# A change to a kernel

A Trainium2 kernel in raw Bass. Each change is traced through the code before it is run; then its result is given, and at the end why.

## The inputs

From the reference program:

~~~python
D_MODEL = 1024
BATCH = 1
SEQ = 512
DEPTH = 1
HG_HEADS = 4
HG_HEAD_K = 128
HG_HEAD_V = 128
HG_KEY = HG_HEADS * HG_HEAD_K
HG_VAL = HG_HEADS * HG_HEAD_V
GLA_HEADS = 4
GLA_HEAD_K = 64
GLA_HEAD_V = 128
GLA_KEY = GLA_HEADS * GLA_HEAD_K
GLA_VAL = GLA_HEADS * GLA_HEAD_V
GLA_GATE_RANK = 16
GLA_GATE_NORMALIZER = 16.0
MIX_WIDTH = HG_VAL + GLA_VAL
IN_SPLITS = (HG_KEY, HG_KEY, HG_VAL, HG_VAL, GLA_KEY, GLA_KEY, GLA_VAL, GLA_GATE_RANK, GLA_VAL)
IN_WIDTH = sum(IN_SPLITS)
CHUNK = 64
PEER_HEADS = 8
PEER_N_KEYS = 128
PEER_N_EXPERTS = PEER_N_KEYS * PEER_N_KEYS
PEER_QUERY_DIM = 256
PEER_HALF = PEER_QUERY_DIM // 2
PEER_TOPK = 16
PEER_BLOCK = 128
EPS = 1e-6
D_MIX = D_MODEL
HEAD_DIM = 64
RET_WIDTH = D_MIX // 2
SB_WIDTH = D_MIX - RET_WIDTH
N_RET_HEADS = RET_WIDTH // HEAD_DIM
N_SB_HEADS = SB_WIDTH // HEAD_DIM
RET_CHUNK = 128
SB_BLOCK = 128
ROPE_BASE = 10000.0
IN_COLS = 4 * RET_WIDTH + 3 * SB_WIDTH
N_KEYS = 128
N_EXPERTS = N_KEYS * N_KEYS
def setup_inputs(seed=0):
    out = dict(first_inputs(seed))
    for name, value in second_inputs(seed + 1).items():
        if name != "x":
            out[name + "_2"] = value
    return out
def setup_inputs(seed=0):
    import zlib
    import numpy as np
    out = dict(_drawn_inputs(seed))
    spreads = {}
    factors = {'hg_lower_logits': 3.486,
     'hg_norm_g': 2.736,
     'sb_q_gain_2': 2.977,
     'sb_k_gain_2': 3.081,
     'gla_norm_g': 3.164,
     'norm2_g': 2.691}
    for name, (base, spread) in spreads.items():
        noise = np.random.default_rng([zlib.crc32(name.encode()), seed]).standard_normal(out[name].shape)
        drawn = base * np.exp(spread * noise) if base else spread * noise
        out[name] = __import__('jax').numpy.asarray(drawn.astype(out[name].dtype))
    for name, factor in factors.items():
        out[name] = (out[name] * factor).astype(out[name].dtype)
    return out
~~~

## The kernel

This version passes the check below. Parts that the changes do not touch are left out, as marked.

~~~python
from contextlib import ExitStack
import numpy as np
import concourse.bass as bass
from concourse import mybir
F32 = mybir.dt.float32
BF16 = mybir.dt.bfloat16
U32 = mybir.dt.uint32
I32 = mybir.dt.int32
ALU = mybir.AluOpType
ACT = mybir.ActivationFunctionType
AX_X = mybir.AxisListType.X
P = 128
D = 1024
KC = D // P
SEQ = 512
NT = SEQ // P
SEC = 512
CHUNK = 64
# ... lines 19 to 25 stand in the diff
QUARTERS = 4
QA = NKEY // QUARTERS
UV = 4
BATCH = 4
# ... lines 30 to 37 stand in the diff
NEG = -3.0e38
TWO_PI = 6.283185307179586
ROUND = 12582912.0
def constants():
# ... lines 42 to 48 left out
    return {
# ... lines 50 to 55 left out
        "c_freq": np.broadcast_to((10000.0 ** (-np.arange(32) / 32)).astype(np.float32), (P, 32)).copy(),
        "c_keys": np.broadcast_to(np.arange(P, dtype=np.float32), (P, P)).copy(),
# ... lines 58 to 81 stand in the diff
def unit(n):
    if n in (0, 4 * GROUPS - 1):
        return ("u", 0) if n == 0 else ("v", 2 * GROUPS - 1)
# ... lines 85 to 87 left out
        self.eng, self.sem, self.n = eng, sem, 0
# ... lines 89 to 93 left out
class Seen:
    def __init__(self, eng):
        self.eng, self.n = eng, {}
    def next(self, sem, by=1):
        self.n[sem.name] = self.n.get(sem.name, 0) + by
        self.eng.wait_ge(sem, self.n[sem.name])
def build(nc, a, out, mod_dram, x_dram, two_pi):
    with ExitStack() as ctx:
        def sb(name, cols, dt=F32):
            return ctx.enter_context(nc.sbuf_tensor(name, [P, cols], dt))[:, :]
        def sem(name):
            return ctx.enter_context(nc.semaphore(name))
        psum = ctx.enter_context(nc.psum_tensor("psum", [P, 8 * 512], F32))[:, :]
        ps = [psum[:, n * 512:(n + 1) * 512] for n in range(8)]
        x = sb("x", NT * D).rearrange("p (t d) -> p t d", t=NT)
        hn = sb("hn", NT * D).rearrange("p (t d) -> p t d", t=NT)
        hT_ = sb("hT", NT * D)
        hT = hT_.rearrange("p (k n) -> p k n", k=KC)
        w_ = sb("w", 2 * KC * SEC)
        wsec = [w_[:, s * KC * SEC:(s + 1) * KC * SEC].rearrange("p (k n) -> p k n", k=KC) for s in range(2)]
        big = sb("big", 64 * 256)
        modm = sb("mod", 6 * D)
# ... lines 116 to 122 left out
        def part(base, at_kib, kib, dt=F32):
            v = base[:, int(at_kib * 256):int((at_kib + kib) * 256)]
            return v if dt == F32 else v.bitcast(dt)
# ... lines 126 to 142 left out
        keysT = part(big, 32, 8).rearrange("p (m n) -> p m n", m=16)
        qst = [part(big, 40 + 2 * b, 2) for b in range(2)]
# ... lines 145 to 168 stand in the diff
        hot = [part(x_, 8 + 3 * b, 3, BF16).rearrange("p (r a t) -> p r a t", r=3, a=QA) for b in range(2)]
        hot_one = part(x_, 14, 1, BF16).rearrange("p (a t) -> p a t", a=QA)
        key_rows = part(x_, 15, 1, BF16).rearrange("p (a t) -> p a t", a=QA)
        rest = part(x_, 14, 1)
        idx = part(tmp, 4, 1, U32)
        g_part_ = part(tmp, 5, 1.5, BF16)
        g_part = g_part_.rearrange("p (r t) -> p r t", r=3)
        gate = part(tmp, 6.5, 2)
# ... lines 177 to 196 left out
        iota = small[:, 240:256]
        ss = small[:, 0:32]
        var = small[:, 32:64]
        std = small[:, 64:96]
        rs = small[:, 96:128]
        nt_ = small[:, 128:160]
        a8, g8, c8 = [[small[:, n + RING * b:n + RING * (b + 1)] for b in range(2)] for n in (160, 168, 176)]
        ccol = sb("ccol", 64)
        lb = sb("lb", 64)
        lb3 = lb[:, 0:24].rearrange("p (r h) -> p r h", r=6)
        bg = lb[:, 32:34]
# ... lines 208 to 214 stand in the diff
        y_dense = [psum[:, n * D:(n + 1) * D] for n in range(len(DENSE))]
        sticks = lev_[:, 0:3 * P].rearrange("p (m n) -> p m n", m=3)
# ... lines 217 to 237 left out
        dve_to_act = sem("dve_to_act")
# ... lines 239 to 249 left out
        low_done = sem("low_rank_done")
        low_copied = sem("low_rank_copied")
# ... lines 252 to 259 stand in the diff
        ada_copied = sem("modulation_copied")
# ... lines 261 to 271 left out
        picks_turned = sem("dense_picks_turned")
        picks_copied = sem("dense_picks_copied")
        x_stored, x_back = sem("x_stored"), sem("x_back")
        ub_in = [sem(f"u_block_landed{b}") for b in range(UV)]
        vb_in = [sem(f"v_block_landed{b}") for b in range(UV)]
        blk_done, blk_gelu = sem("block_multiplied"), sem("block_gelu_ready")
        blk_ready, blk_summed = sem("block_weighed"), sem("block_summed")
        hit_ready, ga_ready = sem("second_keys_spread"), sem("first_keys_spread")
        hit_by_vector = sem("second_keys_spread_by_vector")
        ga_used, ga_copied = sem("gates_multiplied"), sem("gates_copied")
# ... lines 282 to 292 left out
        before = [sum(outputs[:n]) for n in range(len(order) + 1)]
# ... lines 294 to 299 left out
        def _(sp):
# ... lines 301 to 308 left out
            def first_block(layer, e):
                at = layer * NKEY + e
                if e >= UV:
                    sp.wait_ge(blk_done, at - UV + 1)
                sp.dma_start(ub[e % UV], layer_uT[layer][:, e * D:(e + 1) * D].rearrange("p (k n) -> p k n", k=KC))\
                    .then_inc(ub_in[e % UV], 16)
            def second_block(layer, e):
                at = layer * NKEY + e
                if e >= UV:
                    sp.wait_ge(blk_summed, at - UV + 1)
                sp.dma_start(vb[e % UV], layer_v[layer][e * P:(e + 1) * P, :]).then_inc(vb_in[e % UV], 16)
            def set_x_aside(layer):
                sp.wait_ge(src_ready, 12 if layer == 0 else 40)
# ... lines 322 to 334 stand in the diff
                        for n, t in enumerate(DENSE):
# ... lines 336 to 342 left out
            sp.dma_start(iota, a["c_iota"]).then_inc(cst_in, 16)
            sp.dma_start(keyno, a["c_keys"]).then_inc(cst_in, 16)
# ... lines 345 to 355 left out
            def modulation(n):
                if n:
                    sp.wait_ge(ada_done, n)
                sp.dma_start(ada_b[n // NH], a["ada_b_2"][None, n * SEC:(n + 1) * SEC]).then_inc(ada_row_in, 16)
                if ada_at[n] + 2 < 25:
                    load_section(ada_at[n] + 2)
                sp.wait_ge(ada_copied, n + 1)
                sp.dma_start(mod_dram[:, n * SEC:(n + 1) * SEC], mod_row[n // NH]).then_inc(ada_stored, 16)
# ... lines 364 to 369 left out
            sp.wait_ge(ada_stored, 16 * NH)
            sp.dma_start(keysT, layer_keys[0].rearrange("d (m n) -> d m n", m=16)).then_inc(keys_in, 16)
            sp.dma_start(rows[:, 2, :], a["norm_f_g"].partition_broadcast(P)).then_inc(keys_in, 16)
# ... lines 373 to 379 stand in the diff
                load_section(n)
            for n in range(NH, 12):
                modulation(n)
            expert_blocks(0)
            sp.wait_ge(blk_summed, NKEY)
            sp.dma_start(modm[:, 0:2 * D], mod_dram[0, 0:2 * D].partition_broadcast(P)).then_inc(first_in, 16)
            sp.dma_start(rows[:, 0, :], a["norm1_gain_2"].partition_broadcast(P)).then_inc(first_in, 16)
            sp.wait_ge(v_free, len(GATHERED) * SLOTS)
            load_section(25)
            load_section(26)
            sp.dma_start(modm[:, 2 * D:5 * D], mod_dram[0, 2 * D:5 * D].partition_broadcast(P)).then_inc(mod_in, 16)
# ... lines 391 to 400 left out
            for h in range(8):
                if h >= 2:
                    sp.wait_ge(wt_ready, NT * (h - 1))
                else:
                    sp.wait_ge(blk_ready, NKEY)
# ... lines 406 to 410 left out
            for n in range(34, 38):
# ... lines 412 to 418 stand in the diff
            for t in range(NT):
# ... lines 420 to 423 left out
        def _(pe):
# ... lines 425 to 491 left out
            def first_product(layer, e):
                at = layer * NKEY + e
                pe.wait_ge(ub_in[e % UV], 16 * (at // UV + 1))
                if e >= 2:
                    pe.wait_ge(blk_gelu, at - 1)
                for k in range(KC):
                    last = nc.tensor.matmul(ps[4 + e % 2][:, 0:ND], ub[e % UV][:, k, :], hT[:, k, ND:SEQ],
                                            start=k == 0, stop=k == KC - 1)
                last.then_inc(blk_done, 1)
            def second_product(layer, e):
                at = layer * NKEY + e
                pe.wait_ge(vb_in[e % UV], 16 * (at // UV + 1))
# ... lines 504 to 515 stand in the diff
                m = (layer * QUARTERS + q) * WIDES + n // 4
                if by_scalar(q, n):
                    pe.wait_ge(hit_ready, scalar_batches(layer, q, n + 1))
                else:
                    pe.wait_ge(hit_by_vector, vector_batches(layer, q, n + 1))
                if n % 4 == 0:
                    pe.wait_ge(ga_ready, m + 1)
                    if q == 0 and n < 8:
                        pe.wait_ge(picks_copied, len(DENSE) * (layer + 1))
                    else:
                        pe.wait_ge(ga_copied, m - 1)
                for j in range(BATCH):
                    t = n % 4 * BATCH + j
                    for r in range(3):
                        last = nc.tensor.matmul(ps[6 + n // 4 % 2][:, t * QA:(t + 1) * QA], hits[n % HITS][:, j * P:(j + 1) * P],
                                                hot[n // 4 % 2][:, r, :, t], start=r == 0, stop=r == 2)
                last.then_inc(ga_used, 1)
            def dense_experts(layer):
                if layer == 0:
# ... lines 535 to 547 stand in the diff
            transpose_tokens()
# ... lines 549 to 594 left out
            def modulation(n):
                if n in (0, NH):
                    pe.wait_ge(pj_free[1], n_out[0] // 2)
                w = section()
                if n >= 1:
                    pe.wait_ge(ada_copied, n)
                for k in range(KC):
                    nc.tensor.matmul(ps[1][0:1, :], ccol[:, KC + k:KC + k + 1], w[:, k, :], start=k == 0, stop=False)
                seen.next(ada_row_in, 16)
                nc.tensor.matmul(ps[1][0:1, :], ones[0:1, 0:1], ada_b[n // NH], start=False, stop=True).then_inc(ada_done, 1)
# ... lines 605 to 619 left out
            transpose_tokens()
# ... lines 621 to 633 stand in the diff
                w = section()
# ... lines 635 to 702 left out
            pe.wait_ge(sc_used, 32)
# ... lines 704 to 712 stand in the diff
            seen, step, steps = Seen(act), Chain(act, c_act), Chain(act, c_spread)
# ... lines 714 to 721 left out
            def turned(dst):
# ... lines 723 to 725 left out
                nc.scalar.activation(dst, ps[2 + n % 2].rearrange("p (c n) -> p c n", c=4), ACT.Copy).then_inc(tr_free[n % 2], 1)
# ... lines 727 to 748 left out
            for c in range(4):
                bank, free = projected()
                nc.scalar.activation(qT[:, c, :], bank, ACT.Silu).then_inc(free, 1)
            for c in range(4):
                bank, free = projected()
                nc.scalar.activation(kT[:, c, :], bank, ACT.Sigmoid).then_inc(free, 1)
            for t in range(NT):
                bank, free = projected()
# ... lines 757 to 780 left out
            def modulation(n):
                act.wait_ge(ada_done, n + 1)
                if n:
                    act.wait_ge(ada_stored, 16 * n)
                nc.scalar.activation(mod_row[n // NH], ps[1][0:1, :], ACT.Copy).then_inc(ada_copied, 1)
# ... lines 786 to 829 left out
            def queries(layer):
                for m in range(17):
                    if m < 16:
                        bank, free = projected()
# ... lines 834 to 836 left out
                    if m:
# ... lines 838 to 842 left out
                        nc.scalar.activation(scores[1][:, c], bank[:, P:2 * P], ACT.Copy).then_inc(sc_used, 1)
            def gate_exp(t):
                seen.next(dve_to_act)
                nc.scalar.activation(gate[:, t * SLOTS:(t + 1) * SLOTS], gate[:, t * SLOTS:(t + 1) * SLOTS], ACT.Exp)\
                    .then_inc(act_to_dve, 1)
            def copy_picks(layer, n):
                act.wait_ge(picks_turned, len(DENSE) * layer + n + 1)
                cols = slice(n * P, (n + 1) * P)
                nc.scalar.activation(nibT[:, cols], ps[6 + n][:, P:2 * P], ACT.Copy, scale=-1.0)
                nc.scalar.activation(iaT[:, cols], ps[6 + n][:, 0:P], ACT.Copy)
# ... lines 853 to 862 stand in the diff
                    act.wait_ge(picks_copied, len(DENSE) * (layer + 1))
                if at >= HITS:
                    act.wait_ge(ga_used, at - HITS + 1)
                for j in range(BATCH):
                    last = nc.scalar.activation(hits[n % HITS][:, j * P:(j + 1) * P], keyno, ACT.Abs,
                                                bias=nibT[:, n * BATCH + j:n * BATCH + j + 1])
                steps(last)
# ... lines 870 to 882 stand in the diff
                nc.scalar.activation(g8[g % 2], a8[g % 2], ACT.Gelu).then_inc(act_out, 1)
            def dense_acts(layer):
                for n in range(BATCHES):
                    if by_scalar(0, n):
# ... lines 887 to 909 stand in the diff
                if layer == 0:
                    for t in (1, 2, 3):
                        seen.next(x_ready)
                        squares(t)
# ... lines 914 to 928 stand in the diff
                squares(t)
# ... lines 930 to 933 left out
            nc.scalar.activation(cos, ang, ACT.Sin, scale=0.5).then_inc(act_to_dve, 1)
# ... lines 935 to 938 left out
            for t in range(NT):
                bank, free = projected()
                nc.scalar.activation(rv[:, t, :], bank, ACT.Copy).then_inc(free, 1)
            for t in range(NT):
                bank, free = projected()
                nc.scalar.activation(rg[:, t, :], bank, ACT.Silu).then_inc(free, 1)
            for dst in (sqT, skT):
                for t in range(NT):
                    bank, free = projected()
# ... lines 948 to 952 left out
            for t in range(NT):
                bank, free = projected()
# ... lines 955 to 958 left out
            for n in range(8 * NT + 1):
# ... lines 960 to 969 left out
                if n >= 1:
# ... lines 971 to 975 left out
                    nc.scalar.activation(st1[h % 2][:, j, j * P:SEQ], ps[6 + m % 2][:, 0:SEQ - j * P], ACT.Exp).then_inc(w_exp, 1)
# ... lines 977 to 979 left out
            act.wait_ge(pv_used, 8 + 16)
# ... lines 981 to 993 stand in the diff
            seen, step, chosen = Seen(dve), Chain(dve, c_dve), Chain(dve, c_top)
            picks, spreads = Chain(dve, c_picks), Chain(dve, c_first)
            n_out = [0]
            tt, ts, stt = nc.vector.tensor_tensor, nc.vector.tensor_scalar, nc.vector.scalar_tensor_tensor
            def spread(v, shape):
                while len(v.shape) < len(shape):
                    v = v.unsqueeze(len(v.shape))
                return v.to_broadcast(shape)
# ... lines 1002 to 1130 left out
            for t in range(NT):
# ... lines 1132 to 1136 left out
                for m in range(2):
                    half = hn[:, t, m * 512:(m + 1) * 512]
# ... lines 1139 to 1144 left out
            for s in range(2):
                for t in range(NT):
                    bank, free, _ = projected()
# ... lines 1148 to 1167 left out
            def all_done(step):
                step.eng.wait_ge(step.sem, step.n)
            def head_experts(t, p):
# ... lines 1171 to 1175 left out
                for i, count, wide, at in ((0, 1, 16, 0), (1, 3, 8, 16), (4, 4, 4, 40), (8, 8, 1, 56)):
                    shape = [P, 2, count, wide]
# ... lines 1178 to 1180 left out
                yield
                at = [(2 * p + n) * TOPK for n in range(2)]
                all_done(step)
# ... lines 1184 to 1260 stand in the diff
                spreads(tt(rest, rest, g_part[:, 1, :], ALU.subtract))
                spreads(nc.vector.tensor_copy(g_part[:, 2, :], rest))
                def first_keys(q, m):
                    at = (layer * QUARTERS + q) * WIDES + m
                    c = slice(m * WIDE, (m + 1) * WIDE)
                    if at >= 2:
                        dve.wait_ge(ga_used, 4 * (at - 1))
                    spreads(tt(hot_one, key_rows, first_no[q][:, c].unsqueeze(1).to_broadcast([P, QA, WIDE]), ALU.is_equal))
                    tt(hot[m % 2], hot_one.unsqueeze(1).to_broadcast([P, 3, QA, WIDE]),
                       g_part[:, :, c].unsqueeze(2).to_broadcast([P, 3, QA, WIDE]), ALU.mult).then_inc(ga_ready, 1)
                    dve.wait_ge(ga_ready, at + 1)
                def second_keys(n):
# ... lines 1273 to 1275 left out
                    shape = [P, BATCH, P]
# ... lines 1277 to 1279 left out
                def weigh_block(e):
                    at = layer * NKEY + e
                    q, j = divmod(e, QA)
# ... lines 1283 to 1307 stand in the diff
                            score_rows(layer, g)
# ... lines 1309 to 1312 left out
                dve.wait_ge(blk_summed, (layer + 1) * NKEY)
# ... lines 1314 to 1316 left out
                if layer == 0:
                    seen.next(ss_done, NT)
                    rstd(NT, D)
                    for t in range(NT):
                        step(stt(x[:, t, :], x[:, t, :], rs[:, t:t + 1], rows[:, 2, :], ALU.mult, ALU.mult), 0 if t == NT - 1 else t)
# ... lines 1322 to 1329 stand in the diff
                at = layer * 2 * GROUPS + g
                if layer == 0 and g == 0:
                    dve.wait_ge(ada_stored, 16 * 12)
                c = g // GROUPS * SLOTS + g % GROUPS * RING
                dve.wait_ge(act_out, at + 1)
# ... lines 1335 to 1347 stand in the diff
                    dve.wait_ge(x_ready, t + 1)
# ... lines 1349 to 1354 left out
            dve.sem_inc(dve_to_act, 1)
# ... lines 1356 to 1376 left out
            for m in range(2):
                for t in range(NT):
                    bank, free, count = projected()
# ... lines 1380 to 1447 left out
            for t in range(NT):
                hv, shape = by_head(hn[:, t, :], 16, 64)
# ... lines 1450 to 1455 left out
                tt(sh, sh, srow[:, 640:704].unsqueeze(1).to_broadcast(sshape), ALU.mult).then_inc(src_ready, 1)
            for s in range(2):
                for t in range(NT):
                    bank, free, count = projected()
                    cs = slice(s * SEC, (s + 1) * SEC)
                    step(tt(t3, bank, mod[:, 2, cs], ALU.mult))
                    tt(x[:, t, cs], x[:, t, cs], t3, ALU.add).then_inc(free, 1)
                    dve.wait_ge(free, count)
# ... lines 1464 to 1466 left out
        def _(pool):
# ... lines 1468 to 1478 stand in the diff
                    t, at = g // GROUPS, layer * 2 * GROUPS + g
                    if kind == "u":
                        pool.wait_ge(top_ready, layer * len(GATHERED) + t + 1)
# ... lines 1482 to 1506 left out
    mod_dram = nc.dram_tensor("modulation", (1, 6 * D), F32, kind="Internal").ap()
# ... lines 1508 to 1511 left out
~~~

## The check

Each version is built for the chip and then run in the instruction-level simulator with its race detector on. The run must end, and the outputs must be finite and agree with the reference within bounds. A version can fail by a data race, a semaphore race, a deadlock, NaN or inf, wrong values, a read of memory that it has not written, or a refusal by the build. The simulator fills memory that was never written with NaN and refuses most reads of bytes that still belong to an earlier tile.

## Change 1, to the kernel above

~~~diff
--- before.py
+++ after.py
@@ -19,7 +19,6 @@
 EPS = 1e-6
 NH, TOPK, NKEY = 8, 16, 128
 SLOTS = NH * TOPK
-RING = 4
 GATHERED = (0, 1)
 DENSE = (2, 3)
 ND = len(DENSE) * P
@@ -30,8 +29,12 @@
 BATCHES = ND // BATCH
 WIDE = 16
 WIDES = ND // WIDE
-AHEAD = 4
+AHEAD = 16
+ZG = 20
+RING = 4
+ROWS = 6
 HITS = 4
+EARLY_HEADS = 6
 GROUPS = SLOTS // RING
 IN_TILE = (64, 32, 16, 8, 4, 2, 1)
 NLEV = len(IN_TILE) + 1
@@ -58,24 +61,25 @@
         "c_iota": np.broadcast_to(np.arange(16, dtype=np.float32), (P, 16)).copy(),
     }, (split, rest, float(np.float32(TWO_PI - split - rest)))
 def by_scalar(q, n):
-    return q > 0 or n % 4 == 0
+    return q > 0 or n % 3 == 0
 def scalar_batches(layer, q, n):
     return sum(by_scalar(a, b) for a in range(QUARTERS) for b in range(BATCHES)) * layer \
         + sum(by_scalar(a, b) for a in range(q) for b in range(BATCHES)) + sum(by_scalar(q, b) for b in range(n))
 def vector_batches(layer, q, n):
     return (layer * QUARTERS + q) * BATCHES + n - scalar_batches(layer, q, n)
 PAIR_PIECES = 8
-FIRST_PIECES, PIECES = 4 * PAIR_PIECES, 5 * PAIR_PIECES
-EARLY_PIECES = 3 * PAIR_PIECES
-TILE_STEPS = 5
-def batches_due(q, j):
-    first, last = (TILE_STEPS, 30) if q == 0 else (0, 30)
-    if q + 1 == QUARTERS or j < first:
-        return 0
-    return min(BATCHES, -(-BATCHES * (j - first) // (last - first)))
-def pieces_due(t, e):
-    if t == 0:
-        return min(PIECES, EARLY_PIECES + 4 * (e + 1))
+PIECES = 5 * PAIR_PIECES + 1
+EXP_PIECE = PIECES - 5
+EARLY_PIECES = 2 * PAIR_PIECES
+TILE_STEPS = 1
+def due(j, ahead, most, per=1):
+    return 0 if j < 0 else min(most, int(j * per) + ahead)
+def blocks_before(layer, n):
+    first = 1 if layer == 0 else 4
+    return first + (AHEAD - first) * n // BATCHES
+def first_pieces(n):
+    return min(PIECES, EARLY_PIECES + (n + 1) // 2)
+def pieces_due(e):
     return max(0, min(PIECES, (e + 1 - TILE_STEPS) * 3 // 4))
 def units_due(e):
     return max(0, min(4 * GROUPS, (e - TILE_STEPS) * (4 * GROUPS) // (NKEY - 2 - TILE_STEPS)))
@@ -145,24 +149,26 @@
         hn_, x_ = [v.rearrange("p t d -> p (t d)") for v in (hn, x)]
         scores = [part(big, 0, 8), part(hn_, 8, 8), part(big, 16, 8), part(big, 24, 8)]
         late_scores = part(big, 16, 16).rearrange("p (t n) -> p t n", t=2)
-        cand = part(modm, 16, 0.5).rearrange("p (h n) -> p h n", h=2)
-        onehot = part(modm, 16, 2, BF16)
-        place_no = part(modm, 18, 2, BF16).rearrange("p (k s) -> p k s", k=TOPK)
-        ti = [part(big, 8, 1, U32), part(modm, 20, 1, U32), part(modm, 21, 1, U32), part(modm, 20, 1, U32)]
-        tv = part(modm, 22, 0.25).rearrange("p (s k) -> p s k", k=TOPK)
-        of_first, of_second = [part(modm, 22.25 + 0.25 * n, 0.25, BF16) for n in range(2)]
-        tib = part(modm, 22.75, 0.5, BF16)
-        octets, fours = [part(modm, 23.25, 0.5, U32), part(modm, 16, 0.5, U32)]
-        row_no, row_at, row_to = part(modm, 16.5, 0.5), part(modm, 17, 0.5), part(modm, 17.5, 0.5)
-        idf = part(modm, 23.25, 0.5)
-        ur = [part(w_, 4 * b, 4) for b in range(RING)]
-        vr = [part(w_, 16 + 4 * b, 4) for b in range(RING)]
-        gates = [part(big, 32 - 32 * b, 32) for b in range(2)]
+        onehot = part(modm, 16, 3, BF16)
+        row_at, row_to = part(modm, 16, 0.5), part(modm, 16.5, 0.5)
+        cand = part(modm, 17, 0.5).rearrange("p (h n) -> p h n", h=2)
+        place_no = part(modm, 19, 1, BF16).rearrange("p (k s) -> p k s", k=TOPK)
+        ti = [part(big, 8, 1, U32), part(modm, 20, 1, U32), part(big, 44, 1, U32), part(big, 45, 1, U32)]
+        tv = part(modm, 21, 0.25).rearrange("p (s k) -> p s k", k=TOPK)
+        of_first, of_second = [part(modm, 21.25 + 0.25 * n, 0.25, BF16) for n in range(2)]
+        tib = part(modm, 21.75, 0.5, BF16)
+        octets, fours = [part(modm, 22.25 + 0.5 * n, 0.5, U32) for n in range(2)]
+        row_no = part(modm, 23.25, 0.5)
+        idf = part(modm, 22.25, 0.5)
+        ur = [part(w_, 4 * b, 4) for b in range(4)] + [part(big, 4 * b, 4) for b in range(2)]
+        vr = [part(w_, 16 + 4 * b, 4) for b in range(4)] + [part(big, 8 + 4 * b, 4) for b in range(2)]
+        gates_ = part(big, 32, 32)
+        gates = [gates_.rearrange("p (a i j) -> p a j i", a=QA, i=8), gates_.rearrange("p (j i a) -> p a j i", a=QA, i=8)]
         ub = [part(modm, 4 * b, 4).rearrange("p (k n) -> p k n", k=KC) for b in range(UV)]
         vb = [rows[:, 0, :], rows[:, 1, :], srow, part(tmp, 0, 4)]
         first_no = [part(hT_, 2 * (q // 2) + 0.5 * (q % 2), 0.5, BF16) for q in range(QUARTERS)]
         nibT = hT[:, 2, 0:ND]
-        zg = [hT[:, 3 + n, 0:ND] for n in range(4)]
+        zg = [hT[:, 3 + n, 0:ND] for n in range(4)] + [part(big, 16 + n, 1) for n in range(ZG - 4)]
         iaT = hT[:, 7, 0:ND]
         second_no = part(hT_, 14, 0.5, BF16)
         hits = [part(lev_, b, 1, BF16) for b in range(HITS)]
@@ -208,7 +214,8 @@
         keyno = sb("key_numbers", P)
         keyno16 = sb("key_numbers_16", P // 2).bitcast(BF16)
         top_ = sb("chosen", 1024)
-        ia, ib = [part(top_, 0.5 * n, 0.5) for n in range(2)]
+        ia = [part(top_, 0, 0.5), part(big, 46, 0.5)]
+        ib = [part(top_, 0.5, 0.5), part(big, 46.5, 0.5)]
         bv = [part(big, 9, 0.5)] + [part(top_, 1 + 0.5 * (b % 2), 0.5) for b in (0, 1, 0)]
         bp = [part(big, 9.5, 0.5, U32)] + [part(top_, 2 + 0.5 * (b % 2), 0.5, U32) for b in (0, 1, 0)]
         gT = part(top_, 3, 1)
@@ -252,8 +259,8 @@
         sc_done = sem("keys_scored")
         sc_used = sem("key_scores_copied")
         top_ready = sem("experts_chosen")
-        u_in = [sem(f"u_landed{b}") for b in range(RING)]
-        v_in = [sem(f"v_landed{b}") for b in range(RING)]
+        u_in = [sem(f"u_landed{b}") for b in range(ROWS)]
+        v_in = [sem(f"v_landed{b}") for b in range(ROWS)]
         u_free, v_free = sem("u_slots_free"), sem("v_slots_free")
         act_out, c8_ready = sem("gelu_ready"), sem("weights_of_group_ready")
         ada_done = sem("modulation_done")
@@ -322,13 +329,13 @@
                 for n, t in enumerate(DENSE):
                     sp.dma_start(x_dram[n * P:(n + 1) * P, :], x[:, t, :]).then_inc(x_stored, 16)
             def expert_blocks(layer):
-                for e in range(AHEAD, 2 * AHEAD):
+                for e in range(UV, AHEAD + UV):
                     first_block(layer, e)
                 for e in range(NKEY):
-                    if e + 2 * AHEAD < NKEY:
-                        first_block(layer, e + 2 * AHEAD)
-                    if e + AHEAD < NKEY:
-                        second_block(layer, e + AHEAD)
+                    if e + AHEAD + UV < NKEY:
+                        first_block(layer, e + AHEAD + UV)
+                    if e + UV < NKEY:
+                        second_block(layer, e + UV)
                     if e == NKEY - 24:
                         sp.wait_ge(ga_used, (layer + 1) * QUARTERS * BATCHES)
                         sp.wait_ge(x_stored, 32 * (layer + 1))
@@ -373,7 +380,7 @@
             load_section(17)
             load_section(18)
             set_x_aside(0)
-            for e in range(AHEAD):
+            for e in range(UV):
                 first_block(0, e)
                 second_block(0, e)
             for n in range(19, 23):
@@ -412,7 +419,7 @@
                 load_section(n)
                 if n == 34:
                     set_x_aside(1)
-                    for e in range(AHEAD):
+                    for e in range(UV):
                         first_block(1, e)
                         second_block(1, e)
             expert_blocks(1)
@@ -504,12 +511,12 @@
                 pe.wait_ge(blk_ready, at + 1)
                 for n in range(len(DENSE)):
                     for c in range(2):
-                        last = nc.tensor.matmul(y_dense[n][:, c * 512:(c + 1) * 512], zg[e % 4][:, n * P:(n + 1) * P],
+                        last = nc.tensor.matmul(y_dense[n][:, c * 512:(c + 1) * 512], zg[e % ZG][:, n * P:(n + 1) * P],
                                                 vb[e % UV][:, c * 512:(c + 1) * 512], start=e == 0, stop=e == NKEY - 1)
                 last.then_inc(blk_summed, 1)
             def turn_picks(layer, n):
                 pe.wait_ge(picks_ready, len(DENSE) * layer + n + 1)
-                for r, v in enumerate((ia, ib, gate[:, DENSE[n] * SLOTS:(DENSE[n] + 1) * SLOTS])):
+                for r, v in enumerate((ia[n], ib[n], gate[:, DENSE[n] * SLOTS:(DENSE[n] + 1) * SLOTS])):
                     last = nc.tensor.transpose(ps[6 + n][:, r * P:(r + 1) * P], v, ident)
                 last.then_inc(picks_turned, 1)
             def gates_of_batch(layer, q, n):
@@ -535,13 +542,16 @@
                     pe.wait_ge(ada_copied, 12)
                 for n in range(BATCHES):
                     gates_of_batch(layer, 0, n)
+                    for e in range(blocks_before(layer, n), blocks_before(layer, n + 1)):
+                        first_product(layer, e)
                 for e in range(NKEY):
                     q, j = divmod(e, QA)
                     if e + AHEAD < NKEY:
                         first_product(layer, e + AHEAD)
                     second_product(layer, e)
-                    for n in range(batches_due(q, j - 1), batches_due(q, j)):
-                        gates_of_batch(layer, q + 1, n)
+                    if q + 1 < QUARTERS:
+                        for n in range(due(j - 1, 4, BATCHES, 2), due(j, 4, BATCHES, 2)):
+                            gates_of_batch(layer, q + 1, n)
                 if layer == 0:
                     pe.wait_ge(x_ready, NT)
             seen.next(cst_in, 16 * 14)
@@ -621,13 +631,11 @@
             queries(0)
             modulation(8)
             modulation(9)
+            modulation(10)
             turn_picks(0, 0)
-            modulation(10)
             modulation(11)
-            pe.wait_ge(sc_used, 16)
-            for e in range(AHEAD):
-                first_product(0, e)
             turn_picks(0, 1)
+            first_product(0, 0)
             dense_experts(0)
             transpose_tokens()
             def project_and_turn():
@@ -704,9 +712,9 @@
             first_product(1, 0)
             first_product(1, 1)
             turn_picks(1, 0)
+            turn_picks(1, 1)
             first_product(1, 2)
             first_product(1, 3)
-            turn_picks(1, 1)
             dense_experts(1)
         @block.scalar
         def _(act):
@@ -853,10 +861,10 @@
                 nc.scalar.activation(gT[:, cols], ps[6 + n][:, 2 * P:3 * P], ACT.Copy).then_inc(picks_copied, 1)
             def block_gelu(layer, e):
                 at = layer * NKEY + e
-                if e >= 4:
-                    act.wait_ge(blk_summed, at - 3)
+                if e >= ZG:
+                    act.wait_ge(blk_summed, at - ZG + 1)
                 act.wait_ge(blk_done, at + 1)
-                nc.scalar.activation(zg[e % 4], ps[4 + e % 2][:, 0:ND], ACT.Gelu).then_inc(blk_gelu, 1)
+                nc.scalar.activation(zg[e % ZG], ps[4 + e % 2][:, 0:ND], ACT.Gelu).then_inc(blk_gelu, 1)
             def hit_batch(layer, q, n):
                 at = (layer * QUARTERS + q) * BATCHES + n
                 if n == 0:
@@ -870,13 +878,10 @@
                 nc.scalar.activation(hits[n % HITS], hits[n % HITS], ACT.Relu, scale=-1.0, bias=1.0).then_inc(hit_ready, 1)
             def copy_gates(layer, q, m):
                 act.wait_ge(ga_used, 4 * ((layer * QUARTERS + q) * WIDES + m + 1))
-                if q == 1 and m == 0:
-                    act.wait_ge(top_ready, layer * len(GATHERED) + 1)
-                if q >= 2 and m == 0:
-                    act.wait_ge(blk_ready, layer * NKEY + (q - 1) * QA)
-                g3 = gates[q % 2].rearrange("p (a t) -> p a t", t=ND)
-                nc.scalar.activation(g3[:, :, m * WIDE:(m + 1) * WIDE], ps[6 + m % 2].rearrange("p (t a) -> p a t", a=QA), ACT.Copy)\
-                    .then_inc(ga_copied, 1)
+                if q:
+                    act.wait_ge(blk_ready, layer * NKEY + (q - 1) * QA + 2 * m + 2)
+                nc.scalar.activation(gates[q % 2][:, :, 2 * m:2 * m + 2, :],
+                                     ps[6 + m % 2].rearrange("p (j i a) -> p a j i", a=QA, i=8), ACT.Copy).then_inc(ga_copied, 1)
             def group_gelu(layer, g):
                 at = layer * 2 * GROUPS + g
                 act.wait_ge(u_free, RING * (at + 1))
@@ -887,23 +892,29 @@
                         hit_batch(layer, 0, n)
                     if n >= 5 and n % 4 == 1:
                         copy_gates(layer, 0, n // 4 - 1)
+                    if n >= 5:
+                        for e in range(blocks_before(layer, n - 5), blocks_before(layer, n - 4)):
+                            block_gelu(layer, e)
+                    if first_pieces(n - 2) <= EXP_PIECE < first_pieces(n - 1):
+                        gate_exp(0)
                 copy_gates(layer, 0, WIDES - 1)
+                for e in range(blocks_before(layer, BATCHES - 5), AHEAD):
+                    block_gelu(layer, e)
                 for e in range(NKEY):
                     q, j = divmod(e, QA)
                     for u in range(units_due(e - 2), units_due(e - 1)):
                         kind, g = unit(u)
                         if kind == "u":
                             group_gelu(layer, g)
-                    if e + 3 < NKEY:
-                        block_gelu(layer, e + 3)
-                    for n in range(batches_due(q, j - 2), batches_due(q, j - 1)):
-                        if n % 4 == 3:
-                            copy_gates(layer, q + 1, n // 4)
-                    for n in range(batches_due(q, j), batches_due(q, j + 1)):
-                        hit_batch(layer, q + 1, n)
-                    for t in GATHERED:
-                        if e and pieces_due(t, e - 2) <= FIRST_PIECES < pieces_due(t, e - 1):
-                            gate_exp(t)
+                    if e and e + AHEAD - 1 < NKEY:
+                        block_gelu(layer, e + AHEAD - 1)
+                    if q + 1 < QUARTERS:
+                        for m in range(due(j - 2, 1, WIDES, 0.5), due(j - 1, 1, WIDES, 0.5)):
+                            copy_gates(layer, q + 1, m)
+                        for n in range(due(j - 1, 6, BATCHES, 2), due(j, 6, BATCHES, 2)):
+                            hit_batch(layer, q + 1, n)
+                    if e and pieces_due(e - 2) <= EXP_PIECE < pieces_due(e - 1):
+                        gate_exp(1)
                     if layer == 0 and e and units_due(e - 2) < 2 * GROUPS + 1 <= units_due(e - 1):
                         seen.next(x_ready)
                         squares(0)
@@ -914,15 +925,14 @@
                     root(NT)
             queries(0)
             modulation(8)
+            modulation(9)
             gate_exp(DENSE[0])
-            modulation(9)
+            modulation(10)
+            gate_exp(DENSE[1])
             copy_picks(0, 0)
-            modulation(10)
             modulation(11)
-            for e in range(3):
-                block_gelu(0, e)
-            gate_exp(DENSE[1])
             copy_picks(0, 1)
+            block_gelu(0, 0)
             dense_acts(0)
             seen.next(dve_to_act)
             for t in range(NT):
@@ -981,13 +991,14 @@
             squares_of_heads(16)
             mixed_to_queries(1)
             queries(1)
+            block_gelu(1, 0)
             gate_exp(DENSE[0])
-            block_gelu(1, 0)
             block_gelu(1, 1)
+            gate_exp(DENSE[1])
             copy_picks(1, 0)
+            copy_picks(1, 1)
             block_gelu(1, 2)
-            gate_exp(DENSE[1])
-            copy_picks(1, 1)
+            block_gelu(1, 3)
             dense_acts(1)
         @block.vector
         def _(dve):
@@ -1184,77 +1195,93 @@
                 yield from top16(step, [(cand[:, n, :], bv[t][:, at[n]:at[n] + TOPK], bp[t][:, at[n]:at[n] + TOPK])
                                         for n in range(2)])
                 all_done(step)
-            def numbers_and_gates(t):
-                step, half = picks, SLOTS // 2
-                by_place = lambda v: v.rearrange("p (k h) -> p h k", h=NH)
-                oh3 = onehot.rearrange("p (k s) -> p k s", k=TOPK)
-                oh4 = onehot.rearrange("p (k j h) -> p k j h", k=TOPK, h=NH)
-                tib4 = tib.rearrange("p (m k h) -> p m k h", m=2, h=NH)
-                gt3 = by_place(gate[:, t * SLOTS:(t + 1) * SLOTS])
-                bv3 = bv[t].rearrange("p (h k) -> p h k", k=TOPK)
-                total, share = ss[:, 16:16 + NH], rs[:, 16:16 + NH]
-                tt(gt3, bv3, bv3[:, :, 0:1].to_broadcast([P, NH, TOPK]), ALU.subtract).then_inc(dve_to_act, 1)
-                step(nc.vector.tensor_copy(tib4, ti[t].rearrange("p (h m k) -> p m k h", h=NH, m=2)))
-                step(ts(octets, bp[t], 3, None, ALU.logical_shift_right), 1)
-                step(ts(fours, bp[t], 2, None, ALU.logical_shift_right), 1)
-                step(ts(row_no, octets, -1.0, 0.0, ALU.add, ALU.max))
-                step(stt(row_no, fours, -6.0, row_no, ALU.add, ALU.max))
-                step(stt(row_no, bp[t], -48.0, row_no, ALU.add, ALU.max))
+            def numbers(t, h0, h1):
+                step, count = picks, h1 - h0
+                at, slots = h0 * TOPK, count * TOPK
+                c = slice(at, at + slots)
+                by_place = lambda v: v[:, c].rearrange("p (k h) -> p h k", h=count)
+                by_head_ = lambda v: v[:, c].rearrange("p (h k) -> p h k", h=count)
+                oh = onehot[:, 0:slots * TOPK]
+                tib4 = tib[:, 2 * at:2 * (at + slots)].rearrange("p (m k h) -> p m k h", m=2, h=count)
+                of_ti = ti[t][:, 2 * at:2 * (at + slots)].rearrange("p (h m k) -> p m k h", h=count, m=2)
+                step(nc.vector.tensor_copy(tib4, of_ti), 1)
+                step(ts(octets[:, c], bp[t][:, c], 3, None, ALU.logical_shift_right), 1)
+                step(ts(fours[:, c], bp[t][:, c], 2, None, ALU.logical_shift_right), 1)
+                step(ts(row_no[:, c], octets[:, c], -1.0, 0.0, ALU.add, ALU.max))
+                step(stt(row_no[:, c], fours[:, c], -6.0, row_no[:, c], ALU.add, ALU.max))
+                step(stt(row_no[:, c], bp[t][:, c], -48.0, row_no[:, c], ALU.add, ALU.max))
                 yield
-                step(ts(row_at, row_no, 8.0, 8.0, ALU.mult, ALU.add), 1)
-                step(ts(row_to, row_no, 4.0, 24.0, ALU.mult, ALU.add), 1)
-                step(stt(row_at, row_no, 16.0, row_at, ALU.mult, ALU.min), 1)
-                step(stt(row_to, row_no, 48.0, row_to, ALU.add, ALU.min))
-                step(tt(row_at, row_at, row_to, ALU.min))
-                hk = [v.rearrange("p (h k) -> p h k", h=NH) for v in (row_no, row_at, bp[t])]
-                step(nc.vector.tensor_copy(by_place(of_first), hk[0]), 1)
-                step(tt(by_place(of_second), hk[2], hk[1], ALU.subtract))
+                step(ts(row_at[:, c], row_no[:, c], 8.0, 8.0, ALU.mult, ALU.add), 1)
+                step(ts(row_to[:, c], row_no[:, c], 4.0, 24.0, ALU.mult, ALU.add), 1)
+                step(stt(row_at[:, c], row_no[:, c], 16.0, row_at[:, c], ALU.mult, ALU.min), 1)
+                step(stt(row_to[:, c], row_no[:, c], 48.0, row_to[:, c], ALU.add, ALU.min))
+                step(tt(row_at[:, c], row_at[:, c], row_to[:, c], ALU.min), 1)
+                step(nc.vector.tensor_copy(by_place(of_first), by_head_(row_no)))
+                step(tt(by_place(of_second), by_head_(bp[t]), by_head_(row_at), ALU.subtract))
                 yield
                 for m, (of, dst) in enumerate(((of_first, ia), (of_second, ib))):
-                    for b in range(2):
-                        c = slice(b * half, (b + 1) * half)
-                        step(tt(oh3, of[:, c].unsqueeze(1).to_broadcast([P, TOPK, half]), place_no, ALU.is_equal))
-                        step(tt(oh4, oh4, tib4[:, m].unsqueeze(2).to_broadcast([P, TOPK, TOPK // 2, NH]), ALU.mult))
-                        step(nc.vector.tensor_reduce(dst[:, c], onehot.rearrange("p (k s) -> p s k", k=TOPK), AX_X, ALU.add))
-                        if b == 0:
-                            yield
-                    if m == 0:
-                        yield
+                    shape = [P, TOPK, slots // 32, 32]
+                    step(tt(oh.rearrange("p (k r s) -> p k r s", k=TOPK, s=32),
+                            of[:, c].rearrange("p (r s) -> p r s", s=32).unsqueeze(1).to_broadcast(shape),
+                            place_no.unsqueeze(2).to_broadcast(shape), ALU.is_equal))
+                    oh4 = oh.rearrange("p (k j h) -> p k j h", k=TOPK, h=count)
+                    step(tt(oh4, oh4, tib4[:, m].unsqueeze(2).to_broadcast([P, TOPK, TOPK, count]), ALU.mult))
+                    for k in (8, 4, 2):
+                        step(tt(oh[:, 0:k * slots], oh[:, 0:k * slots], oh[:, k * slots:2 * k * slots], ALU.add))
+                    step(tt(dst[t % 2 if t in DENSE else 0][:, c], oh[:, 0:slots], oh[:, slots:2 * slots], ALU.add))
+                    yield
+            def gate_parts(t):
+                g, v = gate[:, t * SLOTS:(t + 1) * SLOTS], bv[t].rearrange("p (h k) -> p h k", k=TOPK)
+                for h0, h1 in ((0, EARLY_HEADS), (EARLY_HEADS, NH)):
+                    yield g[:, h0 * TOPK:h1 * TOPK].rearrange("p (k h) -> p h k", h=h1 - h0), v[:, h0:h1, :], slice(h0, h1)
+            def last_numbers_and_gates(t):
+                step = picks
+                for g, v, h in gate_parts(t):
+                    last = tt(g, v, v[:, :, 0:1].to_broadcast([P, h.stop - h.start, TOPK]), ALU.subtract)
+                last.then_inc(dve_to_act, 1)
+                yield from numbers(t, EARLY_HEADS, NH)
                 if t in GATHERED:
-                    step(stt(idf, ia, float(NKEY), ib, ALU.mult, ALU.add))
+                    step(stt(idf, ia[0], float(NKEY), ib[0], ALU.mult, ALU.add))
                     step(nc.vector.tensor_copy(idx[:, t * SLOTS:(t + 1) * SLOTS], idf))
-                yield
+                total, share = ss[:, 16:16 + NH], rs[:, 16:16 + NH]
                 seen.next(act_to_dve)
-                step(nc.vector.tensor_reduce(total, gt3, AX_X, ALU.add))
+                for g, v, h in gate_parts(t):
+                    step(nc.vector.tensor_reduce(total[:, h], g, AX_X, ALU.add), 1)
+                all_done(step)
                 step(nc.vector.reciprocal(share, total))
-                yield
-                step(tt(gt3, gt3, spread(share, [P, NH, TOPK]), ALU.mult))
+                for g, v, h in gate_parts(t):
+                    step(tt(g, g, spread(share[:, h], [P, h.stop - h.start, TOPK]), ALU.mult), 1)
+                all_done(step)
                 dve.sem_inc(picks_ready if t in DENSE else top_ready, 1)
-                yield
             def tile_experts(t, first):
                 for p in range(first, 4):
                     yield from head_experts(t, p)
-                yield from numbers_and_gates(t)
+                yield from numbers(t, 0, EARLY_HEADS)
+                yield from last_numbers_and_gates(t)
+                yield
             def peer(layer):
                 skip(16)
-                step(nc.vector.tensor_copy(place_no, iota.unsqueeze(2).to_broadcast([P, TOPK, SLOTS // 2])))
+                step(nc.vector.tensor_copy(place_no, iota.unsqueeze(2).to_broadcast([P, TOPK, 32])))
+                step(nc.vector.tensor_copy(keyno16, keyno))
                 for p in range(4):
                     dve.wait_ge(sc_used, 16 * layer + 4 * (p + 1))
-                    for t in DENSE + (0,) if p < 3 else DENSE:
+                    for t in DENSE + (0,) if p < 2 else DENSE:
                         for _ in head_experts(t, p):
                             pass
-                for n, t in enumerate(DENSE):
-                    if n:
-                        dve.wait_ge(picks_turned, len(DENSE) * layer + n)
-                    for _ in numbers_and_gates(t):
+                    if p == 2:
+                        for t in DENSE:
+                            for _ in numbers(t, 0, EARLY_HEADS):
+                                pass
+                for t in DENSE:
+                    for _ in last_numbers_and_gates(t):
                         pass
                 dve.wait_ge(x_stored, 32 * (layer + 1))
+                spreads(nc.vector.tensor_copy(key_rows, spread(keyno[:, 0:QA], [P, QA, WIDE])))
                 dve.wait_ge(picks_copied, len(DENSE) * (layer + 1))
-                spreads(nc.vector.tensor_copy(key_rows, spread(keyno[:, 0:QA], [P, QA, WIDE])))
-                spreads(nc.vector.tensor_copy(keyno16, keyno))
                 for q in range(QUARTERS):
-                    spreads(ts(first_no[q], iaT, float(-q * QA), None, ALU.add))
-                spreads(ts(second_no, nibT, -1.0, None, ALU.mult))
+                    spreads(ts(first_no[q], iaT, float(-q * QA), None, ALU.add), 3)
+                all_done(spreads)
+                spreads(ts(second_no, nibT, -1.0, None, ALU.mult), 1)
                 spreads(nc.vector.tensor_copy(g_part[:, 0, :], gT))
                 spreads(tt(rest, gT, g_part[:, 0, :], ALU.subtract))
                 spreads(nc.vector.tensor_copy(g_part[:, 1, :], rest))
@@ -1283,25 +1310,26 @@
                     if j == 0:
                         dve.wait_ge(ga_copied, (layer * QUARTERS + q + 1) * WIDES)
                     dve.wait_ge(blk_gelu, at + 1)
-                    tt(zg[e % 4], zg[e % 4], gates[q % 2][:, j * ND:(j + 1) * ND], ALU.mult).then_inc(blk_ready, 1)
+                    z = zg[e % ZG].rearrange("p (j i) -> p j i", i=8)
+                    tt(z, z, gates[q % 2][:, j, :, :], ALU.mult).then_inc(blk_ready, 1)
+                chooser = [tile_experts(0, EARLY_PIECES // PAIR_PIECES), tile_experts(1, 0)]
                 for n in range(BATCHES):
                     if n % 4 == 0:
                         first_keys(0, n // 4)
                     if not by_scalar(0, n):
                         second_keys(n)
-                early = [EARLY_PIECES, 0]
-                chooser = [tile_experts(t, early[t] // PAIR_PIECES) for t in GATHERED]
+                    for _ in range(first_pieces(n - 1), first_pieces(n)):
+                        next(chooser[0])
                 weigh_block(0)
                 for e in range(NKEY):
                     q, j = divmod(e, QA)
                     if e + 1 < NKEY:
                         weigh_block(e + 1)
-                    for n in range(batches_due(q, j), batches_due(q, j + 1)):
-                        if n % 4 == 0:
-                            first_keys(q + 1, n // 4)
-                    for t in GATHERED:
-                        for _ in range(max(early[t], pieces_due(t, e - 1)), pieces_due(t, e)):
-                            next(chooser[t])
+                    if q + 1 < QUARTERS:
+                        for m in range(due(j - 1, 2, WIDES, 0.5), due(j, 2, WIDES, 0.5)):
+                            first_keys(q + 1, m)
+                    for _ in range(pieces_due(e - 1), pieces_due(e)):
+                        next(chooser[1])
                     for n in range(units_due(e - 1), units_due(e)):
                         kind, g = unit(n)
                         if kind == "u":
@@ -1322,8 +1350,10 @@
             def score_rows(layer, g):
                 at = layer * 2 * GROUPS + g
                 for b in range(RING):
-                    dve.wait_ge(u_in[b], 16 * (at + 1))
-                    nc.vector.tensor_tensor_reduce(out=ur[b], in0=ur[b], in1=hn[:, g // GROUPS, :], scale=1.0, scalar=0.0,
+                    n = RING * at + b
+                    row = ur[n % ROWS]
+                    dve.wait_ge(u_in[n % ROWS], 16 * (n // ROWS + 1))
+                    nc.vector.tensor_tensor_reduce(out=row, in0=row, in1=hn[:, g // GROUPS, :], scale=1.0, scalar=0.0,
                                                    op0=ALU.mult, op1=ALU.add, accum_out=a8[g % 2][:, b:b + 1])\
                         .then_inc(u_free, 1)
             def add_rows(layer, g):
@@ -1335,13 +1365,15 @@
                 tt(c8[g % 2], g8[g % 2], gate[:, c:c + RING], ALU.mult).then_inc(c8_ready, 1)
                 dve.wait_ge(c8_ready, at + 1)
                 for b in range(RING):
-                    dve.wait_ge(v_in[b], 16 * (at + 1))
+                    n = RING * at + b
+                    row = vr[n % ROWS]
+                    dve.wait_ge(v_in[n % ROWS], 16 * (n // ROWS + 1))
                     if g % GROUPS == 0 and b == 0:
-                        last = ts(y, vr[b], c8[g % 2][:, b:b + 1], None, ALU.mult)
+                        last = ts(y, row, c8[g % 2][:, b:b + 1], None, ALU.mult)
                     else:
-                        last = stt(y, vr[b], c8[g % 2][:, b:b + 1], y, ALU.mult, ALU.add)
+                        last = stt(y, row, c8[g % 2][:, b:b + 1], y, ALU.mult, ALU.add)
                     last.then_inc(v_free, 1)
-                    dve.wait_ge(v_free, RING * at + b + 1)
+                    dve.wait_ge(v_free, n + 1)
             def finish_tile(layer, t, y):
                 if layer == 0:
                     tt(x[:, t, :], x[:, t, :], y, ALU.add).then_inc(x_ready, 1)
@@ -1468,11 +1500,12 @@
             pool.wait_ge(ada_done, 12)
             def fetch(table, ring, landed, free, at, t, g):
                 for b in range(RING):
-                    if at:
-                        pool.wait_ge(free, RING * (at - 1) + b + 1)
+                    n = RING * at + b
+                    if n >= ROWS:
+                        pool.wait_ge(free, n - ROWS + 1)
                     c = t * SLOTS + g * RING + b
-                    nc.gpsimd.indirect_dma_start(ring[b], None, table, bass.IndirectOffsetOnAxis(idx[:, c:c + 1], 0))\
-                        .then_inc(landed[b], 16)
+                    nc.gpsimd.indirect_dma_start(ring[n % ROWS], None, table, bass.IndirectOffsetOnAxis(idx[:, c:c + 1], 0))\
+                        .then_inc(landed[n % ROWS], 16)
             for layer in range(2):
                 for n in range(4 * GROUPS):
                     kind, g = unit(n)
~~~

### Trace

1. Hunks in order.
   - Constants: `AHEAD` 4 to 16, `ZG = 20`, `ROWS = 6`, `EARLY_HEADS = 6`, `by_scalar` by n % 3, new piece and due schedules.
   - Buffers: one 32 KiB `gates_` at big 32 with two views; `zg[4..19]` at big 16..32; fifth and sixth `ur`/`vr` rows at big 0..16; `ti[2]`, `ti[3]`, `ia[1]`, `ib[1]` at big 44..47; modm 16..24 re-laid.
   - `u_in`, `v_in` become six semaphores each.
   - SP loops count with `UV`.
   - PE: `zg[e % ZG]`, first products inside the batch loop, a new gate schedule, removed `wait_ge(sc_used, 16)`, reordered picks.
   - ACT: `zg` ring, `copy_gates` waits and layout, `gate_exp` and pick order.
   - DVE: `numbers`, `last_numbers_and_gates`, prologue, `weigh_block`, row rings.
   - Pool: `fetch` ring.

2. Gates share storage; does quarter q+1 overwrite unread gates of q? The even view puts (a, i, j) at a*256 + i*32 + j; the odd view puts token pair (j, i) and expert a at j*256 + i*32 + a. An odd write of m covers rows j = 2m, 2m+1, which under the even view are experts 2m, 2m+1. An even write of m covers low digits 2m, 2m+1, which under the odd view are the same experts. The wait is `blk_ready >= layer*NKEY + (q-1)*QA + 2*m + 2`, so exactly those two experts have been weighed. For m = 0, q = 1 it asks for 2; for m = 15, 32. The next quarter's j = 0 waits for all `ga_copied`. Token 16m+t is (2m + t//8, t%8) on both the PSUM side `(j i a)` and the `zg` side `(j i)`. The count fits to the element.

3. Does the first gate write hit live data in big 32..64? `ti[2]`, `ti[3]` and `ia[1]` are read by DVE or by `turn_picks` before `picks_turned` reaches 2; ACT waits for that in `copy_picks(·, 1)` ahead of `dense_acts`. `keysT` and `qst` end at 44 and are done before the scores that the picks need. Ordered.

4. `zg[4..19]` lies over `scores[2]`, `scores[3]`. First write is `block_gelu` of e = 4 inside `dense_acts`, after `copy_picks(·, 1)`, hence after DVE finished both dense tiles. Reuse: block e waits `blk_summed >= at - 19`, i.e. block e-20 summed. e = 20 waits 1. In layer 1, blocks 0..3 go to hT, whose low columns are free after the queries.

5. The removed `sc_used` wait: do first products still follow score copies? `first_product(0, 0)` now follows `turn_picks(0, 1)`, which waits `picks_ready` 2; DVE gave that after `sc_used` 16. Order remains by the chain.

6. Prologue of dense experts. `blocks_before(0, n) = 1 + 15n//64`: block 1 after batch 4, block 2 after batch 8, block 15 after batch 63. ACT's copies trail by five batches, and its tail range runs from `blocks_before(layer, 59)` to 16, so no block is skipped. `first_product(15)` needs `blk_gelu` 14, block 13, emitted after PE batch 55 and copied at ACT n = 60, before `copy_gates(0, 15)`. SP first loads 4..19, block 19 waiting `blk_done` 16; the loop's first trip loads 20 after `blk_done` 17, given by PE e = 0. `second_block(4)` then waits `blk_summed` 1. PE e = 4 needs that one; no cycle.

7. Main schedule per quarter. PE batches after trip j total 2j+4 (64 at j = 30); ACT hits 2j+6 (64 at 29); `first_keys` j//2+2 (16 at 28); copies (j-1)//2+1 (16 at 31). ACT copy at odd j needs 2j+2 batches, given by PE trip j-1, and `blk_ready` j+1, given by DVE trip j-1. Last: DVE trip 31 weighs the next quarter and waits for ACT's copy m = 15, which needs PE trip 30 and block 31 weighed at DVE trip 30. At j = 0, ACT hits 4 and 5 need PE batches 0 and 1, whose hits 0 and 1 precede them. Closed without a cycle.

8. Pieces: could `next` run out? `chooser[0]` starts at pair 2: 16 + 4 + 4 + 1 = 25 yields, and `first_pieces` goes 16 to 41, 25 calls. `chooser[1]`: 32 + 9 = 41, reached at e = 55. `EXP_PIECE` 36 is the piece that increments `dve_to_act`: DVE n = 41, ACT n = 42, DVE's wait at n = 49. For tile 1: DVE e = 50, ACT e = 51, DVE wait e = 55. The eight pieces per pair are partly left out, but that body is unchanged.

9. `numbers`: 96 slots × 16 bf16 is 3 KiB, modm 16..19; `place_no` fits in 19..20. `cand`, `row_at`, `row_to` overlap onehot, but the steps before each reuse wait for everything outstanding. The lag arguments, read as "all but k done", leave `row_to` finished before its min and `octets`, `fours` before theirs. The Trainium skill warns that a same-engine read-after-write on VectorE needs a semaphore; the dependent steps have one. The halving adds keep one nonzero below 128, exact in bf16. Slot order (k h) within each head group matches `gate_parts`. Two writes precede one `dve_to_act` increment; the skill gives VectorE a strict FIFO queue, and the increment sits on the later one.

10. Do `ia` reuse and modulation order hold? Tile 2 uses `ia[0]`, tile 3 `ia[1]`, tile 0 rewrites `ia[0]` after `picks_copied`. PE modulation 10 waits for ACT's modulation 9 copy, ahead of both `gate_exp` calls; no loop through the picks.

11. Row rings: row n waits `free >= n - 5`, so row n-6 was consumed; the landing wait is `16*(n//6+1)` on its own semaphore. n is global, so layer 1 starts at 256, slot 4, consistent on both sides. `ur[4..5]` covers `scores[0]`, `vr[4]` covers `ti[0]`, `bv[0]`, `bp[0]`; Pool waits `top_ready` for tile 0 before the first u, and v comes later. Last unit: `units_due(126) = 128`.

12. `hits` slots now alternate between ACT and DVE. ACT waits `ga_used >= at - HITS + 1`; DVE's own wait is in left-out lines of an unchanged body. PE counts both kinds with the same `by_scalar`.

13. The riskiest new access is the interleaved overwrite of `gates_`; the line `act.wait_ge(blk_ready, layer * NKEY + (q - 1) * QA + 2 * m + 2)` closes it. No fault remains in the printed lines; the forecast is a pass, with residual risk in left-out neighbours of big.

Verdict before the run: it passes the check (chance of passing: 77 in 100).

### Result

The version passed the check. It also gave the right result on a Trainium2 chip.

## Why change 1 passed

A near version deadlocked:

~~~text
DeadlockException: Deadlock detected!
simulate(): machine quiescent with 48 timeline(s) still parked — deadlock:
  core 0 I-16881: parked on SemWait { wait: SyncWait { sync_type: semaphore, id: 155, ant_name: Some("u_slots_free"), wait_mode: sem_ge_imm, wait_value: Some(132), wait_reg: None }, receive_overhead_ns: 8 }
  core 0 I-23879: parked on SemWait { wait: SyncWait { sync_type: semaphore, id: 145, ant_name: Some("u_landed2"), wait_mode: sem_ge_imm, wait_value: Some(352), wait_reg: None }, receive_overhead_ns: 7 }
[cut]
~~~

From that version to this one:

~~~diff
--- before.py
+++ after.py
@@ -69,6 +69,6 @@
     return (layer * QUARTERS + q) * BATCHES + n - scalar_batches(layer, q, n)
 PAIR_PIECES = 8
-PIECES = 5 * PAIR_PIECES
-EXP_PIECE = PIECES - 4
+PIECES = 5 * PAIR_PIECES + 1
+EXP_PIECE = PIECES - 5
 EARLY_PIECES = 2 * PAIR_PIECES
 TILE_STEPS = 1
@@ -79,5 +79,5 @@
     return first + (AHEAD - first) * n // BATCHES
 def first_pieces(n):
-    return min(PIECES, EARLY_PIECES + n // 2)
+    return min(PIECES, EARLY_PIECES + (n + 1) // 2)
 def pieces_due(e):
     return max(0, min(PIECES, (e + 1 - TILE_STEPS) * 3 // 4))
~~~

The place is the count of `next` calls against the yields of `tile_experts`; the rule is in the code. A generator runs the lines after a yield only on the next call, and `dve.sem_inc(...)` on `top_ready` stands after the last yield of `last_numbers_and_gates`, before the bare `yield`.

Tile 1 has 4 × 8 head pieces (the bodies are partly left out; `PAIR_PIECES = 8`), then 4, 4 and 1: 41. `PIECES = 5 * PAIR_PIECES + 1` gives 41 calls, the last at e = 55, so the increment is emitted. For tile 0, `first_pieces(-1)` is 16, so 25 calls meet 16 + 9 yields.

The near version stopped at 40: tile 1's generator halted on yield 40, without the `idx` copy and `top_ready`. Its tile 0 finished only because `n // 2` at n = -1 made `first_pieces(-1)` 15, which gave 25 calls.

The message fits: `u_landed2` at 352 is 16 × 22, row 128, and `u_slots_free` at 132 is 4 × 33, so both wait for group 32, the first of tile 1. Pool's wait on `top_ready` for tile 1 is the likely root; the cut message does not show it. With 41 pieces but the old `n // 2`, tile 0 would get 26 calls for 25 yields (not run).

The trace in hindsight. The forecast was right. Step 8 decided it: it counted 25 and 41 yields against 25 and 41 calls, and both recount. The `EXP_PIECE` placements there (n = 41, 42, 49 and e = 50, 51, 55) recount too. Step 13 named the `gates_` overwrite as riskiest, while the near version broke at the piece count, which step 8 had closed.

Step 8 rested on left-out pair bodies, step 9 on the left-out `Chain` lag, step 12 on the left-out DVE wait for `hits`; the pass settles these doubts for the simulator, and the chip run gave the right result.

To carry over. When a change re-cuts a generator that emits instructions by scheduled `next` calls, count its yields against the calls, from the schedule's value at index -1 to its cap, and check that the last call runs past the final semaphore increment.
